# A change to a kernel

A Trainium2 kernel in raw Bass. Each change is traced through the code before it is run; then its result is given, and at the end why.

## The inputs

From the reference program:

~~~python
D_MODEL = 1024
BATCH = 1
SEQ = 256
DEPTH = 2
N_MIXERS = 2
CONV_WIDTH = 3
MLA_HEADS = 8
Q_LORA = 384
KV_LORA = 256
QK_NOPE = 128
QK_ROPE = 64
QK_HEAD = QK_NOPE + QK_ROPE
V_HEAD = 128
ROPE_THETA = 10000.0
ATTN_BLOCK = 128
PEER_HEADS = 8
PEER_KEYS = 128
PEER_EXPERTS = PEER_KEYS * PEER_KEYS
PEER_DKEY = 256
PEER_HALF = PEER_DKEY // 2
PEER_TOPK = 16
PEER_CHUNK = 128
NORM_EPS = 1e-6
kernel_name = "hybrid_shortconv_mla_peer_adaln"
_drawn_inputs = setup_inputs
def setup_inputs(seed: int = 0) -> dict:
    key = jax.random.key(seed)
    ks = jax.random.split(key, 24)
    f32 = jnp.float32
    n_conv = (DEPTH + N_MIXERS - 1) // N_MIXERS
    n_mla = DEPTH // N_MIXERS
    D = D_MODEL
    def nrm(k, shape, std):
        return jax.random.normal(k, shape, f32) * std
    def gain(k, shape):
        return 1.0 + 0.02 * jax.random.normal(k, shape, f32)
    x = jax.random.normal(ks[0], (BATCH, SEQ, D), f32)
    c = jax.random.normal(ks[1], (BATCH, D), f32)
    positions = jnp.broadcast_to(jnp.arange(SEQ, dtype=jnp.int32)[None, :], (BATCH, SEQ))
    return {
        "x": x,
        "c": c,
        "positions": positions,
        "tok_norm": gain(ks[2], (DEPTH, D)),
        "ch_norm": gain(ks[3], (DEPTH, D)),
        "ada_w": nrm(ks[4], (DEPTH, D, 6 * D), 0.5 * D ** -0.5),
        "ada_b": nrm(ks[5], (DEPTH, 6 * D), 0.02),
        "conv_in_w": nrm(ks[6], (n_conv, D, 3 * D), D ** -0.5),
        "conv_w": nrm(ks[7], (n_conv, CONV_WIDTH, D), CONV_WIDTH ** -0.5),
        "conv_out_w": nrm(ks[8], (n_conv, D, D), D ** -0.5),
        "mla_in_w": nrm(ks[9], (n_mla, D, Q_LORA + KV_LORA + QK_ROPE), D ** -0.5),
        "q_a_norm": gain(ks[10], (n_mla, Q_LORA)),
        "kv_a_norm": gain(ks[11], (n_mla, KV_LORA)),
        "q_b_w": nrm(ks[12], (n_mla, Q_LORA, MLA_HEADS * QK_HEAD), Q_LORA ** -0.5),
        "kv_b_w": nrm(ks[13], (n_mla, KV_LORA, MLA_HEADS * (QK_NOPE + V_HEAD)), KV_LORA ** -0.5),
        "q_norm": gain(ks[14], (n_mla, QK_HEAD)),
        "k_norm": gain(ks[15], (n_mla, QK_HEAD)),
        "mla_out_w": nrm(ks[16], (n_mla, MLA_HEADS * V_HEAD, D), (MLA_HEADS * V_HEAD) ** -0.5),
        "peer_q_w": nrm(ks[17], (DEPTH, D, PEER_HEADS * PEER_DKEY), D ** -0.5),
        "peer_subkeys": nrm(ks[18], (DEPTH, PEER_HEADS, 2, PEER_KEYS, PEER_HALF), PEER_HALF ** -0.5),
        "peer_u": nrm(ks[19], (DEPTH, PEER_EXPERTS, D), D ** -0.5),
        "peer_v": nrm(ks[20], (DEPTH, PEER_EXPERTS, D), 0.5),
    }
def setup_inputs(seed=0):
    import zlib
    import numpy as np
    out = dict(_drawn_inputs(seed))
    spreads = {}
    factors = {'tok_norm': 3.017,
     'ch_norm': 19.67,
     'q_a_norm': 8.0,
     'kv_a_norm': 8.0,
     'q_norm': 8.0,
     'k_norm': 8.0}
    for name, (base, spread) in spreads.items():
        noise = np.random.default_rng([zlib.crc32(name.encode()), seed]).standard_normal(out[name].shape)
        drawn = base * np.exp(spread * noise) if base else spread * noise
        out[name] = __import__('jax').numpy.asarray(drawn.astype(out[name].dtype))
    for name, factor in factors.items():
        out[name] = (out[name] * factor).astype(out[name].dtype)
    return out
~~~

## The kernel

This version passes the check below. Parts that the changes do not touch are left out, as marked.

~~~python
from contextlib import ExitStack
import numpy as np
import concourse.bass as bass
from concourse import mybir
F32 = mybir.dt.float32
F32R = mybir.dt.float32r
BF16 = mybir.dt.bfloat16
F16 = mybir.dt.float16
U32 = mybir.dt.uint32
I32 = mybir.dt.int32
ALU = mybir.AluOpType
ACT = mybir.ActivationFunctionType
AX = mybir.AxisListType
P = 128
D = 1024
KB = D // P
T = 256
TT = T // P
HEADS = 8
Q_LORA, KV_LORA, ROPE, NOPE, VH = 384, 256, 64, 128, 128
HALF_ROPE = ROPE // 2
QB, KVB = Q_LORA // P, KV_LORA // P
# ... lines 23 to 27 left out
RAW = 4
HI, LO = 4, 2
HI_LEAD = HI - 1
ADA = 8
QUART = KEYS // 4
AHEAD = QUART
GT = 16
# ... lines 35 to 45 left out
for _name, _count in [("conv_in", 24), ("conv_out", 8), ("peer_q0", 16), ("mla_in", 7), ("q_b", 6), ("k_b", 4),
                      ("v_b", 2), ("mla_out", 8), ("peer_q1", 16)]:
    DENSE[_name] = _d
    _d += _count
BASE, _n = {}, 0
for _name, _count in STAGES:
    BASE[_name] = _n
    _n += _count
WIDTHS = {BASE["q_b"] + _j: 2 * Q_LORA for _j in range(6)} | {BASE["k_b"] + _j: 2 * KV_LORA for _j in range(4)}
# ... lines 55 to 59 left out
def program(nc, xT_in, c_in, pos_in, vec_in, con_in, ada_in, pan_in, key_in, iota_in, u_in, v_in, out):
    ctx = ExitStack()
    with ctx:
# ... lines 63 to 70 left out
        crow = sb("crow", [P, D])
# ... lines 72 to 74 left out
        raw = sb("raw", [P, RAW, D])
        w_hi = sb("w_hi", [P, HI, D], F32R)
        w_lo = sb("w_lo", [P, LO, D], F32R)
        act_hi = sb("act_hi", [P, KB * T], F32R)
        act_lo = sb("act_lo", [P, KB * T], F32R)
        ada1 = sb("ada1", [P, D])
        arena = sb("arena", [P, 2 * QUART * T])
        ring_g = sb("ring_g", [P, AHEAD * T])
        iota_x = sb("iota_x", [P, KEYS * GT], BF16)
# ... lines 84 to 88 left out
        hot_b = sb("hot_b", [P, 2, KEYS * GT], BF16)
        hot_a = sb("hot_a", [P, 2, QUART * GT], BF16)
        hot_gh = sb("hot_gh", [P, 2, QUART * GT], F16)
        hot_gl = sb("hot_gl", [P, 2, QUART * GT], F16)
# ... lines 93 to 95 left out
        zero = sb("zero", [P, P], F32R)
        act32 = ring_g[:, 0:2048]
        s_sb = ring_g[:, 2048:2816].rearrange("p (e n) -> p e n", e=2)
        pT = ring_g[:, 2816:3584].rearrange("p (e n) -> p e n", e=2)
        cosb = ring_g[:, 3584:3840]
        sinb = ring_g[:, 3840:4096]
# ... lines 102 to 114 stand in the diff
        ada = arena[:, 8192:8192 + ADA * D].rearrange("p (a d) -> p a d", d=D)
        sq = arena[:, 0:2048]
        c_sb = arena[:, 2048:2048 + T]
        u_pad = arena[:, 2560:2560 + T + 2]
        conv_t = arena[:, 3072:3072 + T]
        qn = arena[:, 0:2048]
        qr = arena[:, 2048:3072]
        kn = arena[:, 3072:5120]
        kr = arena[:, 5120:6144]
        vv = arena[:, 6144:8192]
        sqn = arena[:, 8192:10240]
        sqr = arena[:, 10240:11264]
        rot = arena[:, 11264:12288]
        qz = arena[:, 12288:16384]
# ... lines 129 to 132 left out
        topv = arena[:, 0:TT * 2 * TOPK]
        work = arena[:, 256:256 + TT * P]
        cand = arena[:, 512:512 + TT * 256]
        cwork = arena[:, 1024:1024 + TT * 256]
        bestv = arena[:, 1536:1536 + TT * TOPK]
        dec_f = arena[:, 2048:2048 + 2 * SEL]
        tif = arena[:, 2560:2560 + PAIRS * TOPK]
# ... lines 140 to 145 stand in the diff
        PAN = ps[0:2]
        STAT = ps[2]
        SC = ps[3:5]
        TR = ps[5:7]
        OV = ps[7]
# ... lines 151 to 159 left out
        landed = [sem(f"panel_landed{i}") for i in range(RAW)]
        hi_done = sem("panel_hi_ready")
        lo_done = sem("panel_lo_ready")
        pan_done = sem("panel_multiplied")
        evac = {n: sem(f"evacuated_{n}") for n, _ in STAGES}
        ada_landed = [sem(f"ada_landed{i}") for i in range(ADA)]
        ada_used = sem("ada_rows_used")
        ada1_landed = sem("ada1_landed")
        ada1_used = sem("ada1_used")
        ada_seen = sem("ada_slot_seen_free")
# ... lines 170 to 216 left out
        def ring(stage, j, unroll=0, it=0):
            i = BASE[stage] + j
            step = unroll // RAW * 16
            return i % RAW, i % LO, it * step + 16 * (i // RAW + 1), it * unroll + (i + 1)
        @block.sync
        def _(sp):
            def load(src, index, stage, j, unroll=0, it=0, width=D):
                slot, _, _, n = ring(stage, j, unroll, it)
                sp.wait_ge(lo_done, n)
                sp.dma_start(raw[:, slot, 0:width], src[bass.ds(index, 1), :, 0:width].rearrange("o p n -> p (o n)")
# ... lines 227 to 232 stand in the diff
                    for p in range(2):
                        load(pan_in, it * 2 + (DENSE[f"peer_q{l}"] + p), f"sel{l}", 2 * p, 4, it)
                        load(u_in, it * 2 + (k0 + p), f"sel{l}", 2 * p + 1, 4, it)
                with sp.Fori(0, 4) as it:
                    for j in range(4):
                        load(u_in, it * 4 + (k0 + 16 + j), f"ahead{l}", j, 4, it)
                for q in range(3):
                    with sp.Fori(0, 8) as it:
                        for e in range(4):
                            v = k0 + q * QUART + e
                            load(u_in, it * 4 + (v + AHEAD), f"mix{l}", 64 * q + 2 * e, 8, it)
                            load(v_in, it * 4 + v, f"mix{l}", 64 * q + 2 * e + 1, 8, it)
                with sp.Fori(0, 8) as it:
                    for j in range(4):
                        load(v_in, it * 4 + (k0 + 3 * QUART + j), f"last{l}", j, 4, it)
            sp.dma_start(crow[:], c_in.partition_broadcast(P)).then_inc(s_const, 16)
            sp.dma_start(vec[:], vec_in).then_inc(s_const, 16)
# ... lines 250 to 261 stand in the diff
            for j in range(RAW):
                load_panel("mla_in", j)
            sp.wait_ge(x_ready, 2)
            sp.dma_start(posi, pos_in.partition_broadcast(P)).then_inc(s_pos, 16)
            for j in range(RAW, 7):
                load_panel("mla_in", j)
            for j in range(6):
                load_panel("q_b", j, width=2 * Q_LORA)
            for j in range(4):
                load_panel("k_b", j, width=2 * KV_LORA)
            for j in range(2):
                load_panel("v_b", j)
            with sp.Fori(0, 2) as it:
                for j in range(4):
                    load_panel("mla_out", j, 4, it)
            sp.wait_ge(act_ready, 6)
            sp.dma_start(keys, key_in[1]).then_inc(s_key, 16)
            load_experts(1)
            sp.wait_ge(x_ready, 4)
            sp.dma_start(out, xT[:]).then_inc(s_out, 16)
            sp.wait_ge(s_out, 16)
        @block.tensor
        def _(pe):
            def product(bank, slots, col0, kb, act0):
                for k in range(kb):
                    w = slice(col0 + k * P, col0 + (k + 1) * P)
                    a = slice((act0 + k) * T, (act0 + k + 1) * T)
                    pe.matmul(bank, w_hi[:, slots[0], w], act_hi[:, a], start=(k == 0), stop=False)
                    pe.matmul(bank, w_hi[:, slots[0], w], act_lo[:, a], start=False, stop=False)
                    last = pe.matmul(bank, w_lo[:, slots[1], w], act_hi[:, a], start=False, stop=(k == kb - 1))
                return last
            def wait_panel(stage, j, unroll=0, it=0):
                slots = wait_split(stage, j, unroll, it)
                pe.wait_ge(evac[stage], it * unroll + (j + 1))
                return slots
            def full_panel(stage, j, unroll=0, it=0):
                slots = wait_panel(stage, j, unroll, it)
                product(PAN[j % 2][:, 0:T], slots, 0, KB, 0).then_inc(pan_done, 1)
# ... lines 300 to 304 left out
            def wait_split(stage, j, unroll, it):
                slot, lo_slot, _, n = ring(stage, j, unroll, it)
                pe.wait_ge(lo_done, n + RAW)
                return slot, lo_slot
            def u_panel(l, stage, j, unroll, it, nth, bank):
                slots = wait_split(stage, j, unroll, it)
                pe.wait_ge(pan_read[l], nth)
                product(bank[:, 0:T], slots, 0, KB, 0).then_inc(pan_done, 1)
            def v_panel(stage, j, unroll, it, par, e):
                slots = wait_split(stage, j, unroll, it)
                for t in range(TT):
                    a = slice(e * T + t * P, e * T + (t + 1) * P)
                    for wt, parts in ((wt_hi, (0, 1)), (wt_lo, (0,))):
                        for v in parts:
                            for n in range(2):
                                mm = pe.matmul(YB[2 * t + n][:], wt[:, par, a], (w_hi, w_lo)[v][:, slots[v], n * 512:(n + 1) * 512],
                                               start=False, stop=False, skip_group_check=True)
                mm.then_inc(pan_done, 1)
            def scatter(l, par, count):
                pe.wait_ge(hot_ready, count)
                pe.wait_ge(g_read, count)
                hb = hot_b[:, par, :].rearrange("p (b t) -> p b t", t=GT)
                for t in range(GT):
                    o = GB[par][:, t * QUART:(t + 1) * QUART]
                    for part in (hot_gh, hot_gl):
                        mm = pe.matmul(o, hb[:, :, t], part[:, par, :].rearrange("p (a t) -> p a t", t=GT)[:, :, t],
                                       start=(part is hot_gh), stop=(part is hot_gl))
                mm.then_inc(g_done, 1)
            def peer(l):
# ... lines 334 to 336 left out
                with pe.Fori(0, 8) as it:
                    for p in range(2):
                        u_panel(l, f"sel{l}", 2 * p, 4, it, it * 4 + (2 * p + 1), PAN[0])
                        u_panel(l, f"sel{l}", 2 * p + 1, 4, it, it * 4 + (2 * p + 2), PAN[1])
                        pe.wait_ge(pan_read[l], it * 4 + (2 * p + 3))
                        pe.wait_ge(sc_used, it * 2 + (16 * l + p + 1))
                        for t in range(TT):
# ... lines 344 to 359 stand in the diff
                    with pe.Fori(0, 8) as it:
                        for s in range(2):
                            j = 64 * q + 4 * s
                            u_panel(l, f"mix{l}", j, 8, it, it * 4 + (49 + 32 * q + 2 * s), PAN[0])
                            pe.wait_ge(wt_ready, it * 2 + (64 * l + 16 * q + s + 1))
                            v_panel(f"mix{l}", j + 1, 8, it, s, 0)
                            u_panel(l, f"mix{l}", j + 2, 8, it, it * 4 + (50 + 32 * q + 2 * s), PAN[1])
                            scatter(l, s, it * 2 + (64 * l + 16 * (q + 1) + s + 1))
                            v_panel(f"mix{l}", j + 3, 8, it, s, 1)
                with pe.Fori(0, 8) as it:
# ... lines 370 to 374 left out
                for t in range(TT):
                    for g in range(2):
                        if 2 * t + g >= 2:
                            pe.wait_ge(yt_added, 4 * l + 2 * t + g - 1)
                        for k in range(4):
                            o = t * D + (4 * g + k) * P
# ... lines 381 to 383 left out
            def attention():
                square_sums(3)
                pe.wait_ge(act_ready, 4)
                for j in range(7):
                    full_panel("mla_in", j)
# ... lines 389 to 396 left out
                for j in range(6):
                    slots = wait_panel("q_b", j)
                    product(PAN[j % 2][:, 0:T], slots, 0, QB, 0)
                    product(PAN[j % 2][:, T:2 * T], slots, Q_LORA, QB, 0).then_inc(pan_done, 1)
                for j in range(4):
                    slots = wait_panel("k_b", j)
                    product(PAN[j % 2][:, 0:T], slots, 0, KVB, QB)
                    product(PAN[j % 2][:, T:2 * T], slots, KV_LORA, KVB, QB).then_inc(pan_done, 1)
                hi_slots, lo_slots = zip(*[ring("v_b", k)[0:2] for k in range(KVB)])
                pe.wait_ge(lo_done, ring("v_b", KVB - 1)[3] + RAW)
                for n, bank in enumerate((SC[0], SC[1], TR[0], TR[1])):
                    for k in range(KVB):
                        a = slice((QB + k) * T + n // 2 * P, (QB + k) * T + n // 2 * P + P)
                        w = slice(n % 2 * 512, n % 2 * 512 + 512)
                        pe.matmul(bank[:], act_hi[:, a], w_hi[:, hi_slots[k], w], start=(k == 0), stop=False)
                        pe.matmul(bank[:], act_lo[:, a], w_hi[:, hi_slots[k], w], start=False, stop=False)
                        mm = pe.matmul(bank[:], act_hi[:, a], w_lo[:, lo_slots[k], w], start=False, stop=(k == KVB - 1))
                mm.then_inc(pan_done, 2)
                for i in range(8):
# ... lines 416 to 418 left out
                    for e in range(2):
# ... lines 420 to 422 left out
                        for x in range(2):
                            row = (h % 4) if i < 4 else 0
# ... lines 425 to 464 left out
                with pe.Fori(0, 2) as it:
                    for j in range(4):
                        full_panel("mla_out", j, 4, it)
            pe.sem_inc(pan_done, HI)
            pe.sem_inc(g_done, 2)
# ... lines 470 to 472 left out
            with pe.Fori(0, 2) as it:
                for j in range(12):
                    full_panel("conv_in", j, 12, it)
            pe.wait_ge(act_ready, 2)
            with pe.Fori(0, 2) as it:
                for j in range(4):
                    full_panel("conv_out", j, 4, it)
# ... lines 480 to 483 left out
        def _(act):
            def split_hi(stage, j, unroll=0, it=0):
                slot, _, count, n = ring(stage, j, unroll, it)
                width = D if unroll else WIDTHS.get(BASE[stage] + j, D)
                act.wait_ge(landed[slot], count)
                act.wait_ge(pan_done, n)
                nc.scalar.copy(w_hi[:, slot, 0:width], raw[:, slot, 0:width]).then_inc(hi_done, 1)
            def split_act(n, src, width):
                act.wait_ge(f32_ready, n)
                nc.scalar.copy(act_hi[:, 0:width], src).then_inc(act_hi_ready, 1)
            def normalise(n):
# ... lines 495 to 498 left out
                nc.scalar.activation(rms[:, 0:T], STAT[:, 0:T], ACT.Sqrt, bias=eps[:], scale=1.0 / D
                                     ).then_inc(rms_ready, 1)
            def gelu(l, stage, j, unroll, it, bank, slot):
                act.wait_ge(pan_done, ring(stage, j, unroll, it)[3] + HI)
                nc.scalar.activation(ring_g[:, bass.ds(slot * T, T)], bank[:, 0:T], ACT.Gelu).then_inc(pan_read[l], 1)
            def copy_gates(quarter, par, count, token0):
                act.wait_ge(g_done, count + 2)
                g = arena[:, quarter % 2 * QUART * T:(quarter % 2 + 1) * QUART * T].rearrange("p (a t) -> p a t", t=T)
                nc.scalar.mul(g[:, :, bass.ds(token0, GT)], GB[par][:].rearrange("p (t a) -> p a t", a=QUART),
                              1.0 / G_SCALE).then_inc(g_read, 1)
            def split_weighted(par, count):
                act.wait_ge(w_mul, count)
                nc.scalar.copy(wt_hi[:, par, :], w32[:]).then_inc(wt_hi_ready, 1)
            def peer(l):
                normalise(2 * l + 2)
                split_act([3, 7][l], act32, KB * T)
                act.sem_inc(pan_read[l], 2)
                with act.Fori(0, 8) as it:
                    for p in range(2):
                        split_hi(f"sel{l}", 2 * p + HI_LEAD, 4, it)
                        act.wait_ge(pan_done, ring(f"sel{l}", 2 * p, 4, it)[3] + HI)
# ... lines 520 to 532 stand in the diff
                        for s in range(2):
                            j = 64 * q + 4 * s
                            split_hi(f"mix{l}", j + HI_LEAD, 8, it)
                            gelu(l, f"mix{l}", j, 8, it, PAN[0], it * 4 + 2 * s)
                            split_hi(f"mix{l}", j + 1 + HI_LEAD, 8, it)
                            split_hi(f"mix{l}", j + 2 + HI_LEAD, 8, it)
                            gelu(l, f"mix{l}", j + 2, 8, it, PAN[1], it * 4 + (2 * s + 1))
                            copy_gates(q + 1, s, it * 2 + (64 * l + 16 * (q + 1) + s + 1), (it * 2 + s) * GT)
                            split_weighted(1 - s, it * 2 + (64 * l + 16 * q + s + 2))
                            split_hi(f"mix{l}", j + 3 + HI_LEAD, 8, it)
                def last_body(it, end):
                    for s in range(2):
                        if not (end and s and l):
                            split_hi(f"last{l}", 2 * s + HI_LEAD, 4, it)
                        if not (end and s):
                            split_weighted(1 - s, it * 2 + (64 * l + 48 + s + 2))
                        if not (end and l):
                            split_hi(f"last{l}", 2 * s + 1 + HI_LEAD, 4, it)
                with act.Fori(0, 7) as it:
                    last_body(it, False)
                last_body(7, True)
                act.wait_ge(pan_done, ring(f"last{l}", 31)[3] + HI)
# ... lines 555 to 557 left out
            act.sem_inc(g_read, 2)
            act.wait_ge(s_const, 80)
            nc.scalar.activation(crow[:], crow[:], ACT.Silu).then_inc(s_silu, 1)
            for j in range(HI_LEAD):
                split_hi("conv_in", j)
# ... lines 563 to 565 left out
            with act.Fori(0, 2) as it:
                for j in range(12):
                    split_hi("conv_in", j + HI_LEAD, 12, it)
            split_act(2, act32, KB * T)
            with act.Fori(0, 2) as it:
                for j in range(4):
                    split_hi("conv_out", j + HI_LEAD, 4, it)
# ... lines 573 to 578 left out
            for j in range(7):
                split_hi("mla_in", j + HI_LEAD)
# ... lines 581 to 587 left out
            for j in range(6):
                split_hi("q_b", j + HI_LEAD)
            for j in range(4):
                split_hi("k_b", j + HI_LEAD)
            for j in range(KVB):
                split_hi("v_b", j + HI_LEAD)
            act.wait_ge(evac["q_b"], 6 + 2)
            nc.scalar.activation(sqn, qn, ACT.Square)
            nc.scalar.activation(sqr, qr, ACT.Square).then_inc(head_sq, 1)
            for i in range(8):
                if i == 4:
                    act.wait_ge(head_sum, 4)
                    act.wait_ge(evac["k_b"], 4 + 2)
# ... lines 601 to 617 left out
                    nc.scalar.copy(pT[:, (i - 1) % 2, :], TR[(i - 1) % 2][:, 0:384]).then_inc(p_copied, 1)
            split_act(6, act32, KB * T)
            with act.Fori(0, 2) as it:
                for j in range(4):
                    split_hi("mla_out", j + HI_LEAD, 4, it)
# ... lines 623 to 639 stand in the diff
                slot, lo_slot, _, n = ring(stage, j, unroll, it)
                width = D if unroll else WIDTHS.get(BASE[stage] + j, D)
                dve.wait_ge(hi_done, n)
                dve.wait_ge(pan_done, n + HI - LO)
                dve.tensor_tensor(w_lo[:, lo_slot, 0:width], raw[:, slot, 0:width], w_hi[:, slot, 0:width].bitcast(F32),
                                  ALU.subtract).then_inc(lo_done, 1)
            def split_act(n, src, width):
                dve.wait_ge(act_hi_ready, n)
                dve.tensor_tensor(act_lo[:, 0:width], src, act_hi[:, 0:width].bitcast(F32), ALU.subtract
                                  ).then_inc(act_ready, 1)
            def wait_product(stage, j, unroll=0, it=0):
                dve.wait_ge(pan_done, ring(stage, j, unroll, it)[3] + HI)
            def mod_col(l, s):
                return l * 48 + s * KB
            def modulation(col, n):
                dve.drain()
                dve.tensor_tensor(mod[:, bass.ds(col, n)], ada_sum[:, 0:n], vec[:, bass.ds(col + V_ADAB, n)], ALU.add)
                dve.drain()
            def ada_rows(m, half, landings):
                for j in range(4):
                    slot = half * 4 + j
                    dve.wait_ge(ada_landed[slot], landings)
                    dve.tensor_tensor_reduce(out=ada[:, slot, :], in0=ada[:, slot, :], in1=crow[:], scale=1.0,
                                             scalar=0.0, op0=ALU.mult, op1=ALU.add, accum_out=ada_sum[:, j:j + 1]
                                             ).then_inc(ada_used, 1)
# ... lines 665 to 669 left out
            def normalise(n, l, g0, s0):
# ... lines 671 to 676 left out
                dve.tensor_tensor(act32.rearrange("p (k t) -> p k t", t=T), xT[:].rearrange("p (k t) -> p k t", t=T),
                                  rstd[:, 0:T].unsqueeze(1).broadcast_to([P, KB, T]), ALU.mult)
                dve.drain()
                for k in range(KB):
                    i = dve.tensor_scalar(act32[:, k * T:(k + 1) * T], act32[:, k * T:(k + 1) * T], gain[:, k:k + 1],
                                          mod[:, sh + k:sh + k + 1], ALU.mult, ALU.add)
                i.then_inc(f32_ready, 1)
            def add_to_x(stage, l, last_count):
# ... lines 685 to 691 stand in the diff
                                                 scalar=mod[:, bass.ds(it * 4 + (j + mod_col(l, 2)), 1)], in1=xk,
                                                 op0=ALU.mult, op1=ALU.add).then_inc(evac[stage], 1)
                dve.drain()
                dve.sem_inc(x_ready, 1)
            def top16_first(src, vals, idx, spare, after_read=None):
                for t in range(TT):
                    dve.max(vals[t][:, 0:8], src[t])
                dve.drain()
                for t in range(TT):
                    dve.max_index(idx[t][:, 0:8], vals[t][:, 0:8], src[t])
                for t in range(TT):
# ... lines 703 to 705 left out
            def top16_second(vals, idx, spare):
                dve.drain()
                for t in range(TT):
                    dve.max(vals[t][:, 8:16], spare[t])
                dve.drain()
                for t in range(TT):
                    dve.max_index(idx[t][:, 8:16], vals[t][:, 8:16], spare[t])
            def select(l):
                tv = lambda t, p: topv[:, (t * 2 + p) * TOPK:(t * 2 + p + 1) * TOPK]
                ti = lambda t, p: topi[:, (t * 2 + p) * TOPK:(t * 2 + p + 1) * TOPK]
                tiles = range(TT)
                by_tile = lambda a: a.rearrange("p (t n) -> p t n", t=TT)
                def half_first(p, count):
                    dve.wait_ge(sc_done, count)
                    dve.sem_inc(sc_seen, 1)
# ... lines 721 to 729 left out
                bp16 = [bestp[:, t * TOPK:(t + 1) * TOPK] for t in tiles]
# ... lines 731 to 738 left out
                def pairs_second(head):
                    top16_second(bv16, bp16, pairs_left)
                    dve.drain()
                    dve.tensor_copy(top_i[:, :, bass.ds(head * (2 * TOPK), 2 * TOPK)], by_tile(topi))
                    dve.tensor_copy(best_v[:, :, bass.ds(head * TOPK, TOPK)], by_tile(bestv))
# ... lines 744 to 761 stand in the diff
                    head_step(it, False)
                half_first(1, 16 * l + 16)
                half_second(1)
                pairs_first()
                pairs_second(HEADS - 1)
                hk = lambda a: a.rearrange("p t (h k) -> p (t h) k", k=TOPK)
                bv = hk(best_v)
                dve.tensor_tensor(hk(gate), bv, bv[:, :, 0:1].broadcast_to([P, TT * HEADS, TOPK]), ALU.subtract
                                  ).then_inc(gate_in, 1)
                for t in tiles:
                    dve.tensor_scalar(dec_u[:, 0, :], best_p[:, t, :], 4, None, ALU.logical_shift_right)
                    dve.tensor_scalar(dec_u[:, 1, :], best_p[:, t, :], 15, None, ALU.bitwise_and)
                    dve.tensor_copy(tif, top_i[:, t, :])
                    dve.drain()
                    dve.tensor_copy(dec_f, dec_u.rearrange("p x n -> p (x n)"))
# ... lines 777 to 789 left out
                    if t == 0:
                        dve.wait_ge(gate_exp, l + 1)
                        dve.tensor_reduce(esum, hk(gate), AX.X, ALU.add)
# ... lines 793 to 795 left out
                        dve.tensor_tensor(hk(gate), hk(gate), esum.unsqueeze(2).broadcast_to([P, TT * HEADS, TOPK]),
                                          ALU.mult)
                    dve.drain()
                    dve.sem_inc(dec_done, 1)
                for t in tiles:
                    dve.wait_ge(idx_done, TT * l + t + 1)
# ... lines 802 to 808 left out
                dve.tensor_tensor(gl_t[:], g32_t[:], gh_t[:], ALU.subtract)
                dve.drain()
            each = lambda a, n, token0: a[:, bass.ds(token0, GT)].unsqueeze(1).broadcast_to([P, n, GT])
            wide = lambda a: a.rearrange("p (b t) -> p b t", t=GT)
            def second_key_hots(par, count, token0):
                dve.wait_ge(g_done, count)
                dve.tensor_tensor(wide(hot_b[:, par, :]), each(ib_t, KEYS, token0), wide(iota_x[:]), ALU.is_equal)
            def first_key_hots(quarter, par, token0):
                dve.tensor_tensor(wide(hot_a[:, par, :]), each(ia_t, QUART, token0),
                                  wide(iota_x[:, quarter * QUART * GT:(quarter + 1) * QUART * GT]), ALU.is_equal)
                dve.drain()
                for part, g in ((hot_gh, gh_t), (hot_gl, gl_t)):
                    i = dve.tensor_tensor(wide(part[:, par, :]), wide(hot_a[:, par, :]), each(g, QUART, token0),
                                          ALU.mult)
                i.then_inc(hot_ready, 1)
            def weigh(slot, key, count):
                dve.drain()
                dve.wait_ge(g_read, count)
                dve.tensor_tensor(w32[:], ring_g[:, bass.ds(slot * T, 2 * T)], arena[:, bass.ds(key * T, 2 * T)],
                                  ALU.mult).then_inc(w_mul, 1)
            def split_weighted(par, count):
                dve.wait_ge(wt_hi_ready, count)
# ... lines 831 to 841 stand in the diff
                    for s in range(2):
                        j = 64 * q + 4 * s
                        token0 = (it * 2 + s) * GT
                        split_lo(f"mix{l}", j + 1, 8, it)
                        second_key_hots(s, it * 2 + (64 * l + 16 * (q + 1) + s + 1), token0)
                        split_lo(f"mix{l}", j + 2, 8, it)
                        first_key_hots(q + 1, s, token0)
                        split_lo(f"mix{l}", j + 3, 8, it)
# ... lines 850 to 855 left out
                        split_lo(f"mix{l}", j + 4, 8, it)
# ... lines 857 to 859 left out
                for q in range(3):
                    with dve.Fori(0, 7) as it:
                        mix_body(q, it, False)
                    mix_body(q, 7, True)
                def last_body(it, end):
                    for s in range(2):
                        split_lo(f"last{l}", 2 * s + 1, 4, it)
                        if not (end and s):
                            weigh(it * 4 + (2 * s + 2), it * 4 + (QUART + 2 * s + 2), 64 * l + 64 + 2)
                        if not (end and s and l):
                            split_lo(f"last{l}", 2 * s + 2, 4, it)
                        if not (end and s):
                            split_weighted(1 - s, it * 2 + (64 * l + 48 + s + 2))
                with dve.Fori(0, 7) as it:
                    last_body(it, False)
                last_body(7, True)
                for t in range(TT):
# ... lines 877 to 886 left out
                dve.sem_inc(x_ready, 1)
# ... lines 888 to 907 left out
            def rotate(src):
# ... lines 909 to 913 left out
                for o, (m1, m2, op) in enumerate(((cs, sn, ALU.subtract), (sn, cs, ALU.add))):
# ... lines 915 to 920 left out
            def attention():
# ... lines 922 to 925 left out
                dve.drain()
                reduced(sinb, 0.0)
                dve.drain()
                reduced(cosb, np.pi / 2).then_inc(trig_in, 1)
                normalise(3, 1, V_TOK + KB, 0)
# ... lines 931 to 937 stand in the diff
                    i.then_inc(evac["mla_in"], 1)
                dve.drain()
                dve.sem_inc(lat_in, 1)
                dve.wait_ge(lat_rms, 1)
                dve.reciprocal(rstd[:], rms[:])
# ... lines 943 to 945 left out
                    c = V_QA + k
                    lk = lat[:, k * T:(k + 1) * T]
                    i = dve.scalar_tensor_tensor(out=lk, in0=lk, scalar=vec[:, c:c + 1], in1=r, op0=ALU.mult,
                                                 op1=ALU.mult)
                i.then_inc(f32_ready, 1)
# ... lines 951 to 970 stand in the diff
                    dve.reciprocal(rstd[:], rms[:]).then_inc(head_rstd, 1)
                    dve.drain()
                    for e in range(2):
                        h = 2 * (i % 4) + e
                        base, g = (qn, V_QN) if i < 4 else (kn, V_KN)
# ... lines 976 to 995 left out
                dve.sem_inc(qk_ready, 1)
# ... lines 997 to 1021 left out
                dve.sem_inc(f32_ready, 1)
                split_act(6, act32, KB * T)
                add_to_x("mla_out", 1, 3)
# ... lines 1025 to 1027 left out
            dve.sem_inc(lo_done, RAW)
            dve.sem_inc(ada_used, ADA)
            dve.sem_inc(ada1_used, 1)
            dve.sem_inc(sc_used, 2)
            dve.wait_ge(s_const, 80)
            dve.wait_ge(s_silu, 1)
            with dve.Fori(0, 2) as it:
                for half in range(2):
# ... lines 1036 to 1054 stand in the diff
                    dve.tensor_scalar(conv_t, u_pad[:, 0:T], tap(0), None, ALU.mult)
                    for i in (1, 2):
                        dve.drain()
                        dve.scalar_tensor_tensor(out=conv_t, in0=u_pad[:, i:i + T], scalar=tap(i), in1=conv_t,
                                                 op0=ALU.mult, op1=ALU.add)
                    dve.drain()
                    wait_product("conv_in", 3 * b + 2, 12, it)
                    dve.tensor_tensor(act32[:, bass.ds((it * 4 + b) * T, T)], PAN[(3 * b + 2) % 2][:, 0:T], conv_t,
                                      ALU.mult).then_inc(evac["conv_in"], 1)
            dve.drain()
            dve.sem_inc(f32_ready, 1)
            split_act(2, act32, KB * T)
            add_to_x("conv_out", 0, 1)
# ... lines 1068 to 1084 left out
def kernel(x, c, positions, tok_norm, ch_norm, ada_w, ada_b, conv_in_w, conv_w, conv_out_w,
# ... lines 1086 to 1094 left out
    def packed(p, per):
        n, _, w = p.shape
        out = np.zeros((n // per, P, D), p.dtype)
# ... lines 1098 to 1105 left out
    conv_in = np.stack([ci[KB:2 * KB], ci[2 * KB:3 * KB], ci[0:KB]], 1).reshape(3 * KB, P, D)
    lora = Q_LORA + KV_LORA
    rope_in = [np.tile(mla_in_w[0][:, lora + h * HALF_ROPE:lora + (h + 1) * HALF_ROPE], (1, 4)) for h in range(2)]
    mla_in = panels(np.concatenate([mla_in_w[0][:, 0:lora]] + rope_in, 1))
    qb = q_b_w[0].reshape(Q_LORA, HEADS, QK_HEAD)
    qcols = [qb[:, :, 0:NOPE], qb[:, :, NOPE:NOPE + HALF_ROPE], qb[:, :, NOPE + HALF_ROPE:]]
    q_b = packed(panels(np.concatenate([a.reshape(Q_LORA, -1) for a in qcols], 1)), 2)
    kvb = kv_b_w[0].reshape(KV_LORA, HEADS, NOPE + VH)
    k_b = packed(panels(np.ascontiguousarray(kvb[:, :, 0:NOPE]).reshape(KV_LORA, -1)), 2)
    v_b = np.ascontiguousarray(kvb[:, :, NOPE:]).reshape(KVB, P, D)
# ... lines 1116 to 1142 left out
~~~

## The check

Each version is built for the chip and then run in the instruction-level simulator with its race detector on. The run must end, and the outputs must be finite and agree with the reference within bounds. A version can fail by a data race, a semaphore race, a deadlock, NaN or inf, wrong values, a read of memory that it has not written, or a refusal by the build. The simulator fills memory that was never written with NaN and refuses most reads of bytes that still belong to an earlier tile. The race detector takes semaphore waits and drains, with what follows from them, as order. Queue order serves between TensorE's matmuls and transposes, except in the row-tile case below; on another engine it does not order a compute instruction's write after an earlier compute instruction's read, whatever the distance. It also counts as data races, when nothing orders them, two engines on one PSUM bank and 32-partition quadrant, reads included; two matmuls from different row tiles of one tiling mode into one bank and quadrant; and two Pool instructions in which different Q7 cores both read or both write the same 16 partitions, the cores being counted from each operand's start partition. A wait on an engine's compute instruction covers its earlier compute instructions. Most reads of SBUF or PSUM bytes last written under another tensor's name are refused, padding included.

## Change 1, to the kernel above

~~~diff
--- before.py
+++ after.py
@@ -102,13 +102,6 @@
         rms = ring_g[:, 4096:4608]
         rstd = ring_g[:, 4608:5120]
         q_sb = ring_g[:, 5120:5632].rearrange("p (e n) -> p e n", e=2)
-        top_i = ring_g[:, 5632:6144].bitcast(U32).rearrange("p (t n) -> p t n", t=TT)
-        best_v = ring_g[:, 6144:6400].rearrange("p (t n) -> p t n", t=TT)
-        best_p = ring_g[:, 6400:6656].bitcast(U32).rearrange("p (t n) -> p t n", t=TT)
-        gate = ring_g[:, 6656:6912].rearrange("p (t n) -> p t n", t=TT)
-        topi = ring_g[:, 6912:6976].bitcast(U32)
-        bestp = ring_g[:, 6976:7008].bitcast(U32)
-        dec_u = ring_g[:, 7040:7296].bitcast(U32).rearrange("p (x n) -> p x n", x=2)
         ang = ring_g[:, 7296:7552]
         tmp = ring_g[:, 7552:7808]
         posi = ring_g[:, 7808:8064].bitcast(I32)
@@ -140,6 +133,13 @@
         eq = arena[:, 4096:4096 + SEL * TOPK]
         eab = arena[:, 6144:6144 + TT * 2 * SEL]
         esum = arena[:, 6656:6656 + 16]
+        top_i = arena[:, 10240:10752].bitcast(U32).rearrange("p (t n) -> p t n", t=TT)
+        best_v = arena[:, 10752:11008].rearrange("p (t n) -> p t n", t=TT)
+        best_p = arena[:, 11008:11264].bitcast(U32).rearrange("p (t n) -> p t n", t=TT)
+        gate = arena[:, 11264:11520].rearrange("p (t n) -> p t n", t=TT)
+        topi = arena[:, 11520:11584].bitcast(U32)
+        bestp = arena[:, 11584:11616].bitcast(U32)
+        dec_u = arena[:, 11648:11904].bitcast(U32).rearrange("p (x n) -> p x n", x=2)
         keys = arena[:, 8192:8192 + PAIRS * KEYS]
         yrow = arena[:, 0:TT * D]
         ps = [ctx.enter_context(nc.psum_tensor(f"bank{b}", [P, 512], F32)) for b in range(8)]
@@ -227,6 +227,10 @@
                              ).then_inc(landed[slot], 16)
             def load_panel(stage, j, unroll=0, it=0, width=D):
                 load(pan_in, it * unroll + (DENSE[stage] + j), stage, j, unroll, it, width)
+            def load_ada(row, slot):
+                sp.wait_ge(ada_used, row + 1)
+                sp.dma_start(ada[:, slot, :], ada_in[bass.ds(row, 1)].rearrange("o p n -> p (o n)")
+                             ).then_inc(ada_landed[slot], 16)
             def load_experts(l):
                 k0 = KEYS * l
                 with sp.Fori(0, 8) as it:
@@ -250,12 +254,20 @@
             sp.dma_start(xT[:], xT_in).then_inc(s_const, 16)
             sp.dma_start(con[:], con_in).then_inc(s_const, 16)
             sp.dma_start(iota_x[:], iota_in).then_inc(s_const, 16)
+            for j in range(ADA):
+                load_ada(j, j)
+            for j in range(RAW):
+                load_panel("conv_in", j)
+            for j in range(ADA):
+                load_ada(ADA + j, j)
             with sp.Fori(0, 2) as it:
-                for j in range(12):
-                    load_panel("conv_in", j, 12, it)
-            with sp.Fori(0, 2) as it:
-                for j in range(4):
-                    load_panel("conv_out", j, 4, it)
+                for b in range(4):
+                    for j in range(4):
+                        load_ada(it * 16 + (16 + 4 * b + j), b % 2 * 4 + j)
+                    for j in range(3):
+                        load_panel("conv_in", 3 * b + j + RAW, 12, it)
+            for j in range(RAW, 8):
+                load_panel("conv_out", j)
             sp.wait_ge(ada_used, 48 + ADA)
             sp.dma_start(keys, key_in[0]).then_inc(s_key, 16)
             load_experts(0)
@@ -344,16 +356,20 @@
                             mm = pe.matmul(SC[p][:, t * P:(t + 1) * P], q_sb[:, p, t * P:(t + 1) * P],
                                            keys[:, bass.ds((it * 2 + p) * KEYS, KEYS)], start=True, stop=True)
                         mm.then_inc(sc_done, 1)
+                with pe.Fori(0, 2) as it:
+                    for j in range(4):
+                        u_panel(l, f"ahead{l}", j, 4, it, it * 4 + (33 + j), PAN[j % 2])
                 for t in range(TT):
                     pe.wait_ge(dec_done, TT * l + t + 1)
                     for n, src in enumerate((eab[:, (2 * t) * SEL:(2 * t + 1) * SEL],
                                              eab[:, (2 * t + 1) * SEL:(2 * t + 2) * SEL], gate[:, t, :])):
                         mm = pe.transpose(GB[t][:, n * P:(n + 1) * P], src, ident)
                     mm.then_inc(idx_done, 1)
-                with pe.Fori(0, 4) as it:
+                with pe.Fori(0, 2) as it:
                     for j in range(4):
-                        scatter(l, j % 2, it * 4 + (64 * l + j + 1))
-                        u_panel(l, f"ahead{l}", j, 4, it, it * 4 + (33 + j), PAN[j % 2])
+                        for g in range(2):
+                            scatter(l, g, it * 8 + (64 * l + 2 * j + g + 1))
+                        u_panel(l, f"ahead{l}", 8 + j, 4, it, it * 4 + (41 + j), PAN[j % 2])
                 for n in range(4):
                     pe.matmul(YB[n][:], zero[:], act_hi[:, 0:512], start=True, stop=False, skip_group_check=True)
                 for q in range(3):
@@ -520,13 +536,18 @@
                         nc.scalar.copy(q_sb[:, p, :], PAN[0][:, 0:T]).then_inc(pan_read[l], 1)
                         split_hi(f"sel{l}", 2 * p + 1 + HI_LEAD, 4, it)
                         gelu(l, f"sel{l}", 2 * p + 1, 4, it, PAN[1], it * 2 + p)
+                with act.Fori(0, 2) as it:
+                    for j in range(4):
+                        split_hi(f"ahead{l}", j + HI_LEAD, 4, it)
+                        gelu(l, f"ahead{l}", j, 4, it, PAN[j % 2], it * 4 + (16 + j))
                 act.wait_ge(gate_in, l + 1)
                 nc.scalar.activation(gate, gate, ACT.Exp).then_inc(gate_exp, 1)
-                with act.Fori(0, 4) as it:
+                with act.Fori(0, 2) as it:
                     for j in range(4):
-                        split_hi(f"ahead{l}", j + HI_LEAD, 4, it)
-                        copy_gates(0, j % 2, it * 4 + (64 * l + j + 1), (it * 4 + j) * GT)
-                        gelu(l, f"ahead{l}", j, 4, it, PAN[j % 2], it * 4 + (16 + j))
+                        split_hi(f"ahead{l}", 8 + j + HI_LEAD, 4, it)
+                        for g in range(2):
+                            copy_gates(0, g, it * 8 + (64 * l + 2 * j + g + 1), (it * 8 + (2 * j + g)) * GT)
+                        gelu(l, f"ahead{l}", 8 + j, 4, it, PAN[j % 2], it * 4 + (24 + j))
                 split_weighted(0, 64 * l + 1)
                 for q in range(3):
                     with act.Fori(0, 8) as it:
@@ -623,17 +644,43 @@
             peer(1)
         @block.gpsimd
         def _(pool):
-            with pool.Fori(0, 48 // ADA) as it:
-                for j in range(ADA):
-                    pool.wait_ge(ada_used, it * ADA + (j + 1))
-                    pool.sem_inc(ada_seen, 1)
-                    pool.dma_start(ada[:, j, :], ada_in[bass.ds(it * ADA + j, 1)].rearrange("o p n -> p (o n)")
-                                   ).then_inc(ada_landed[j], 16)
+            def split_lo(stage, j, unroll=0, it=0):
+                slot, lo_slot, _, n = ring(stage, j, unroll, it)
+                width = D if unroll else WIDTHS.get(BASE[stage] + j, D)
+                pool.wait_ge(hi_done, n)
+                pool.wait_ge(pan_done, n + HI - LO)
+                pool.tensor_tensor(w_lo[:, lo_slot, 0:width], raw[:, slot, 0:width],
+                                   w_hi[:, slot, 0:width].bitcast(F32), ALU.subtract).then_inc(lo_done, 1)
+            def select_panels(l):
+                with pool.Fori(0, 8) as it:
+                    for j in range(4):
+                        split_lo(f"sel{l}", j, 4, it)
+                with pool.Fori(0, 4) as it:
+                    for j in range(4):
+                        split_lo(f"ahead{l}", j, 4, it)
+                split_lo(f"mix{l}", 0)
+            with pool.Fori(0, 2) as it:
+                for j in range(12):
+                    split_lo("conv_in", j, 12, it)
+            with pool.Fori(0, 2) as it:
+                for j in range(4):
+                    split_lo("conv_out", j, 4, it)
+            select_panels(0)
             with pool.Fori(0, 48) as it:
                 pool.wait_ge(ada1_used, it + 1)
                 pool.sem_inc(ada_seen, 1)
                 pool.dma_start(ada1[:], ada_in[bass.ds(it + 48, 1)].rearrange("o p n -> p (o n)")
                                ).then_inc(ada1_landed, 16)
+            pool.wait_ge(lo_done, ring("mla_in", 0)[3] + RAW)
+            for j in range(1, 7):
+                split_lo("mla_in", j)
+            for stage, count in (("q_b", 6), ("k_b", 4), ("v_b", 2)):
+                for j in range(count):
+                    split_lo(stage, j)
+            with pool.Fori(0, 2) as it:
+                for j in range(4):
+                    split_lo("mla_out", j, 4, it)
+            select_panels(1)
         @block.vector
         def _(dve):
             def split_lo(stage, j, unroll=0, it=0):
@@ -685,7 +732,6 @@
                 dve.sem_inc(evac[stage], 2)
                 with dve.Fori(0, 2) as it:
                     for j in range(4):
-                        split_lo(stage, j + 1, 4, it)
                         wait_product(stage, j, 4, it)
                         xk = xT[:, bass.ds((it * 4 + j) * T, T)]
                         dve.scalar_tensor_tensor(out=xk, in0=PAN[j % 2][:, 0:T],
@@ -744,18 +790,12 @@
                     dve.tensor_copy(best_p[:, :, bass.ds(head * TOPK, TOPK)], by_tile(bestp))
                     dve.drain()
                 def head_step(it, first):
-                    split_lo(f"sel{l}", 1, 4, it)
                     if not first:
                         half_first(1, it * 2 + 16 * l)
                         half_second(1)
-                    split_lo(f"sel{l}", 2, 4, it)
-                    if not first:
                         pairs_first()
-                    split_lo(f"sel{l}", 3, 4, it)
-                    if not first:
                         pairs_second(it - 1)
                     half_first(0, it * 2 + (16 * l + 1))
-                    split_lo(f"sel{l}", 4, 4, it)
                     half_second(0)
                 head_step(0, True)
                 with dve.Fori(1, 8) as it:
@@ -831,11 +871,11 @@
                 dve.tensor_tensor(wt_lo[:, par, :], w32[:], wt_hi[:, par, :].bitcast(F32), ALU.subtract
                                   ).then_inc(wt_ready, 1)
             def experts(l):
-                with dve.Fori(0, 4) as it:
-                    for j in range(4):
-                        second_key_hots(j % 2, it * 4 + (64 * l + j + 1), (it * 4 + j) * GT)
-                        first_key_hots(0, j % 2, (it * 4 + j) * GT)
-                        split_lo(f"ahead{l}", j + 1, 4, it)
+                with dve.Fori(0, 2) as it:
+                    for j in range(8):
+                        second_key_hots(j % 2, it * 8 + (64 * l + j + 1), (it * 8 + j) * GT)
+                        first_key_hots(0, j % 2, (it * 8 + j) * GT)
+                dve.wait_ge(lo_done, ring(f"mix{l}", 0)[3] + RAW)
                 weigh(0, 0, 64 * l + 16 + 2)
                 split_weighted(0, 64 * l + 1)
                 def mix_body(q, it, end):
@@ -931,7 +971,6 @@
                 split_act(4, act32, KB * T)
                 dve.sem_inc(evac["mla_in"], 2)
                 for j in range(7):
-                    split_lo("mla_in", j + 1)
                     wait_product("mla_in", j)
                     dst = lat[:, j * T:(j + 1) * T] if j < 5 else kraw[:, (j - 5) * T:(j - 4) * T]
                     i = dve.tensor_copy(dst, PAN[j % 2][:, 0:T])
@@ -951,20 +990,16 @@
                 split_act(5, lat, 5 * T)
                 dve.sem_inc(evac["q_b"], 2)
                 for j in range(6):
-                    split_lo("q_b", j + 1)
                     wait_product("q_b", j)
                     dve.tensor_copy(arena[:, j * 2 * T:(j + 1) * 2 * T], PAN[j % 2][:]).then_inc(evac["q_b"], 1)
                 dve.sem_inc(evac["k_b"], 2)
                 for j in range(4):
-                    split_lo("k_b", j + 1)
                     wait_product("k_b", j)
                     dve.tensor_copy(kn[:, j * 2 * T:(j + 1) * 2 * T], PAN[j % 2][:]).then_inc(evac["k_b"], 1)
-                split_lo("v_b", 1)
                 wait_product("v_b", 1)
                 for n, bank in enumerate((SC[0], SC[1], TR[0], TR[1])):
                     i = dve.tensor_copy(vv[:, n * 512:(n + 1) * 512], bank[:])
                 i.then_inc(v_copied, 1)
-                split_lo("mla_out", 0)
                 dve.wait_ge(trig, 1)
                 for i in range(8):
                     dve.wait_ge(head_rms, i + 1)
@@ -1036,19 +1071,15 @@
                     ada_rows(it * 2 + half, half, it * 16 + 16)
             normalise(1, 0, V_TOK, 0)
             split_act(1, act32, KB * T)
-            split_lo("conv_in", 0)
             dve.sem_inc(evac["conv_in"], 2)
             with dve.Fori(0, 2) as it:
                 for b in range(4):
-                    split_lo("conv_in", 3 * b + 1, 12, it)
                     wait_product("conv_in", 3 * b, 12, it)
                     dve.tensor_copy(c_sb, PAN[3 * b % 2][:, 0:T]).then_inc(evac["conv_in"], 1)
-                    split_lo("conv_in", 3 * b + 2, 12, it)
                     dve.drain()
                     wait_product("conv_in", 3 * b + 1, 12, it)
                     dve.tensor_tensor(u_pad[:, 2:2 + T], PAN[(3 * b + 1) % 2][:, 0:T], c_sb, ALU.mult
                                       ).then_inc(evac["conv_in"], 1)
-                    split_lo("conv_in", 3 * b + 3, 12, it)
                     dve.drain()
                     ada_rows(it * 4 + (4 + b), b % 2, it * 32 + (16 * (b // 2) + 48))
                     tap = lambda i: vec[:, bass.ds(it * 4 + (V_CONV + i * KB + b), 1)]
~~~

### Trace

1. Hunks in order.
 - `top_i`, `best_v`, `best_p`, `gate`, `topi`, `bestp`, `dec_u` leave `ring_g` 5632..7296.
 - They reappear in `arena` 10240..11904.
 - `load_ada` on the sync queue: `ada_used`, `ada_landed`, `ada`.
 - Start order on sync: ada rows woven between conv_in and conv_out panels.
 - PE: ahead panels 0-7 precede the transposes; panels 8-15 each follow two scatters.
 - ACT: the same split of the ahead stage around `gate_in`/Exp.
 - Pool: the ada loop goes; `split_lo` (`w_lo`, `lo_done`) arrives for conv, sel, ahead, mix 0 and attention.
 - DVE: `split_lo` removed from add_to_x, head_step, ahead, mla_in, q_b, k_b, v_b, mla_out and conv_in; one `lo_done` wait added.

2. Moved views. Ahead gelus 0-7 write slots 16..23, columns 4096..6143, now while selection may run; the old `ring_g` home would clash. In arena, QUART=32 gives 16384 columns. `keys` is 16*128 columns, 8192..10240. The new views run 10240, 10752, 11008, 11264, 11520, 11584, 11648..11904, with no overlap among themselves. `eab`, `eq`, `esum` and `topv` end below 8192. Lines 129-132 are left out. Every view keeps the tensor name arena.

3. Who else writes 10240..11904? `ada` slots 2 and 3; the last DVE use is in the conv loop, with drains before any `pairs_second`. In layer 1, `sqr` and `rot` belong to attention, and scores come from PE after it. `copy_gates` with quarter 1 writes 8192..16384. It waits on `g_done` of a scatter that PE issues after the transposes of `gate`, and `hot_ready` follows all DVE reads of `top_i`. Closed.

4. What still lives in ring_g 4096..8191? `q_sb`, 5120..5632, is slots 20-21. Gelu of ahead 4 waits `pan_done` of that panel, issued by PE after the last score matmul, and a wait covers earlier PE instructions. `rms`/`rstd` (slots 16-19) are last read by normalise, which precedes `act_ready`. Closed.

5. `load_ada`: `sp.wait_ge(ada_used, row + 1)`, with ADA=8 preloaded. Row 8 needs 9, so row 0 is used. Row 16 needs 17, so row 8 is used. Row 47 (it=1, b=3, j=3) needs 48, so row 39 is used. The slot is `b % 2 * 4 + j`: row 16 slot 0, row 20 slot 4, row 47 slot 7, each row mod 8. Landings: rows 0-7 give 16, 8-15 give 32, row 16 gives 48, matching `it * 32 + (16 * (b // 2) + 48)`. The reuse wait comes before each DMA, so two increments of one slot never overlap. The total 48+8 meets the `keys` wait.

6. Panel indices: conv_in 0-3, then `3 * b + j + RAW` gives 4..15 for it=0 and 16..27 for it=1. Panels 24..27 are conv_out 0-3, adjacent in DENSE; then conv_out 4-7. Ring slots follow: i=15 is slot 3, and the unroll-12 step is 48.

7. Can sync block in a cycle? Rows 8-15 wait for DVE's opening `ada_rows`, fed by rows already issued. Rows 24-27 (b=2) wait for rows 16-19, used by DVE at b=0 after products 0 and 1; panels 0-9 were issued by then. Row 32 needs row 24, used at b=2 after product 7; panels to 15 are issued. Conversely, DVE at b needs row 16+4b, issued after panel 3b+3; that load needs the lo split of panel 3b-1, hence product 3b-3, already consumed. No cycle.

8. Pool `split_lo`. Panel 0: `hi_done`>=1, `pan_done`>=3 with 4 preloaded. Panel 2: `pan_done`>=5, so panel 0 is multiplied and its lo slot is free. Raw reuse waits on `lo_done`; that instruction waited on `hi_done`, so both readers are covered. ACT's `w_hi` rewrite waits on `pan_done`, and PE had waited on `lo_done`. The operands are SBUF, all partitions from 0, so each Q7 core keeps its own 16. The Trainium skill forbids GPSIMD only PSUM here and lists TENSOR_TENSOR there. Closed.

9. Can different increments of `lo_done` meet one wait? The opening DVE `sem_inc(lo_done, RAW)` precedes the first load, through sync's wait for 1, hence Pool's first split. DVE waits `ring(f"mix{l}", 0)[3] + RAW` before its mix splits, after Pool's last. DVE's last split for l=0 is last 32, which is mla_in 0; Pool waits for exactly that before mla_in 1. Layer 1 ends with Pool at mix 0, then DVE. Single writer at any time.

10. Coverage: Pool makes conv_in 24, conv_out 8, sel 32, ahead 16 and mix 0. Then mla_in 1-6, q_b 6, k_b 4, v_b 2, mla_out 8 and layer 1's set. Each removed DVE split, including the `j + 1` spills, has one replacement. Narrow q_b/k_b panels keep WIDTHS, so unwritten raw columns stay unread.

11. The ada1 loop now follows `select_panels(0)`. Its DVE reader is in left-out lines; 48 equals 3*8*2 mix steps. Printed head_step and the ahead loop do not use it, and mix 0 needs no later Pool split, so no printed line closes a cycle. No printed wait uses `ada_seen`.

12. Ahead counts. `pan_read` is 2+32 after sel; ahead 0 waits 33, ahead 7 waits 40, ahead 8 waits 41, ahead 15 waits 48, mix 49. Scatter counts with it=0 run 1..8, with it=1 9..16, parity g; DVE j and ACT 2j+g give the same tokens. Ring n for `8 + j` at it=1, j=3 is BASE+16. ACT splits ahead 3-10, then 11-18, the last three being mix 0-2.

13. Does the new order lock? Exp follows gelu of ahead 7; PE makes panels 0-7 before `dec_done`, and Pool feeds them without DVE. Then scatters 1 and 2, panel 8; ACT splits ahead 11 (needs product 7), copies 1 and 2, gelu 8, then ahead 12 (needs product 8). Mix 0's lo split needs product 14, reached after scatter 14. DVE issues all 16 hot sets before its new wait. No lock.

14. Did a removed split carry DVE self-order through `lo_done`, PE and `sc_done`? In head_step, `top16_second` opens with a drain, `top16_first` drains between `max` and `max_index`, and `pairs_second` ends with one. The printed tail already runs half_first(1), half_second(1), pairs_first, pairs_second with no split between. half_second(0) into the next half_first(1) uses the other half's `topv`/`topi`; the spare's rewrite lies in left-out lines 703-705, after that printed drain. In conv, `c_sb`, `u_pad` and `conv_t` each have a drain before reuse. `hot_a` of one parity is rewritten after the other parity's drain. Closed, apart from those hidden lines.

15. Ranking: no fault found. The riskiest new access is Pool writing `w_lo` and `lo_done` beside DVE, closed by the DVE wait on mix 0 and Pool's on mla_in 0. Residual doubt lies in the left-out ada1 reader and arena views. The forecast is a pass.

Verdict before the run: it passes the check (chance of passing: 82 in 100).

### Result

The version failed with a data race.

~~~text
PsumBankConflict: PSUM bank conflict (core 0): PE WRITE(bank0) and the earlier DVE READ(bank0) both use PSUM bank 0, partitions 0-31, and nothing orders them: the earlier instruction is DVE instruction #1297 and engine PE is only synchronized with DVE instructions through #1296.
Prior Instruction I-9729 : DVE TensorCopy wait:S[panel_multiplied]>=320 out=[dt.float32@arena_set+2048:[[16384, 128], [1, 512]]] in=[dt.float32@bank0_set:[[512, 128], [1, 512]]]  update:S[evacuated_q_b]++1
Current Instruction I-3741 :  PE Matmult wait:S[evacuated_k_b]>=1 out=[dt.float32@bank0_set:[[512, 128], [1, 256]]] in=[dt.float32r@act_hi_set+768:[[2048, 128], [1, 256]], dt.float32r@w_hi_set+1024:[[4096, 128], [1, 128]]] start_tensor_calc=True stop_tensor_calc=False tile_size=(128, 128) tile_position=(0, 0) 
~~~

## Trying a fix

PE's `Matmult` waiting for `evacuated_k_b`>=1 is the first product of k_b 0, into `PAN[0]`, bank0. The DVE `TensorCopy` to arena column 2048 is q_b copy j=4, also reading bank0. PE's last q_b wait, for panel 5, asks for `evac["q_b"]` 6: the opening 2 and copies 0 to 3, which fits #1296 against #1297. `dve.sem_inc(evac["k_b"], 2)` follows the copies but is a sequencer increment without a drain, so it does not cover copies 4 and 5. Before the change, DVE's k_b 0 split followed copy 4, and its `lo_done` ordered PE; removing `split_lo("q_b", j + 1)` set the fault off. K_b 1 had the same cover for copy 5, in bank1. A drain before the credit completes both copies. The other printed PAN credits follow `split_act` or drained work that `act_ready` orders.

~~~diff
--- before.py
+++ after.py
@@ -993,4 +993,5 @@
                     wait_product("q_b", j)
                     dve.tensor_copy(arena[:, j * 2 * T:(j + 1) * 2 * T], PAN[j % 2][:]).then_inc(evac["q_b"], 1)
+                dve.drain()
                 dve.sem_inc(evac["k_b"], 2)
                 for j in range(4):
~~~

The drain completes q_b copies 4 and 5 before either k_b credit, so PE's waits for 1 and 2 order the first writes to both PAN banks. Counts and space stay unchanged. DVE's copies need only the q_b products, which need no k_b credit, so the drain closes no cycle. The remaining risk is another order once carried by DVE's splits, in left-out attention or ada1 lines; the printed chains show none, so a pass is likelier than not. Chance of passing: 80 in 100.

The patched version passed the check.

The run confirms that the one drain removes the reported conflict and that no other fault shows in this check; the patched version was not run on a chip. The patch cures the fault. It gives up only DVE's freedom to raise the k_b credits before q_b copies 4 and 5 complete, and keeps the whole change. For q_b and mla_out, "that `act_ready` orders" rests on PE waits in left-out lines.

## Why change 1 failed

The rule that decides the case is on the Trainium skill's PSUM page: a semaphore increment that the sequencer executes does not by itself signal that earlier engine instructions have completed; here no drain or wait in front of it covers q_b copies 4 and 5.

Before the change, the protection was the DVE split of the next stage's panel, issued after the copy, whose `lo_done` PE waits for. Pool now makes that split. Its `lo_done` still follows the q_b products that it waited for, and with them q_b copies 0 to 3 at most, but no longer copy 4 or 5.

On a chip an overlap would raise `PSUM_COLLISION` and return wrong data. Product q_b 5 lies between the two accesses, so how often they overlap is not known.

The trace in hindsight. No step visited the q_b to k_b hand-over of the `PAN` banks. Step 10 found that "Each removed DVE split, including the `j + 1` spills, has one replacement": it counted splits without asking which DVE reads PE had been ordered behind through their `lo_done`. Step 14 put the right question for DVE against itself ("DVE self-order") and never for PE against DVE.

The printed lines were enough: `wait_panel` shows both waits, and the bare `dve.sem_inc(evac["k_b"], 2)` meets the second one for the first two panels.

Step 9's single-writer argument for `lo_done` stands, but says nothing on this. Step 15's "no fault found" is false. The recounted numbers in steps 5 to 8, 12 and 13 hold, and the patched version leaves them as they are.

To carry over. When work that increments a semaphore moves to another engine, list every wait on that semaphore and ask which earlier reads and writes of the old engine it also covered. A preloading `sem_inc` that frees a PSUM bank needs a completion signal, such as a drain, in front of it, unless another wait already orders the earlier accesses to that bank.
